# A change to a kernel

A Trainium2 kernel in raw Bass. Each change is traced through the code before it is run; then its result is given, and at the end why.

## The inputs

From the reference program:

~~~python
D_MODEL = 1024
BATCH = 1
SEQ = 256
DEPTH = 1
HEAD_DIM_A = 64
N_HEADS_A = 8
WIDTH_A = N_HEADS_A * HEAD_DIM_A
DILATED_BRANCHES = ((128, 1), (512, 4), (2048, 16))
N_HEADS_B = 8
QK_NOPE_DIM = 64
QK_ROPE_DIM = 32
V_HEAD_DIM = 64
QK_HEAD_DIM_B = QK_NOPE_DIM + QK_ROPE_DIM
Q_LORA_RANK = 768
KV_LORA_RANK = 256
WIDTH_B = N_HEADS_B * V_HEAD_DIM
ROPE_THETA = 10000.0
MIX_WIDTH = WIDTH_A + WIDTH_B
D_FF = 4 * D_MODEL
REL_BUCKETS = 32
REL_MAX_DIST = 2048
Q_BLOCK = 128
EPS = 1e-6
IN_SPLITS = (WIDTH_A, WIDTH_A, WIDTH_A, Q_LORA_RANK, KV_LORA_RANK, QK_ROPE_DIM)
IN_WIDTH = sum(IN_SPLITS)
DEPTH_2 = 2
PLE_DIM = 256
N_HEADS = 16
HEAD_DIM = 64
ATT_DIM = N_HEADS * HEAD_DIM
NSA_KV_HEADS = 4
NSA_KV_DIM = NSA_KV_HEADS * HEAD_DIM
CMP_BLOCK = 32
CMP_STRIDE = 16
CMP_HIDDEN = 256
SEL_BLOCK = 64
SEL_TOPN = 16
WINDOW = 512
NSA_Q_BLOCK = 64
NSA_PROJ = ATT_DIM + 6 * NSA_KV_DIM + 3 * N_HEADS
MOBA_KV_HEADS = 4
MOBA_KV_DIM = MOBA_KV_HEADS * HEAD_DIM
MOBA_BLOCK = 256
def setup_inputs(seed=0):
    out = dict(first_inputs(seed))
    for name, value in second_inputs(seed + 1).items():
        if name != "x":
            out[name + "_2"] = value
    return out
def setup_inputs(seed=0):
    import zlib
    import numpy as np
    out = dict(_drawn_inputs(seed))
    spreads = {}
    factors = {'qnorm_a_g': 4.199,
     'knorm_a_g': 4.011,
     'cq_norm_g': 5.852,
     'ckv_norm_g': 3.437,
     'qnorm_b_g': 3.586,
     'knorm_b_g': 3.232,
     'ln_ple_2': 5.016,
     'a_q_norm_2': 6.274,
     'a_k_norm_2': 4.851,
     'a_ck_pos_2': 7.173,
     'kv_norm_2': 3.31,
     'k_norm_shared_2': 5.31,
     'b_q_norm_2': 5.324,
     'moe_b_group_2': 6.15,
     'moe_b_expert_2': 3.996}
    for name, (base, spread) in spreads.items():
        noise = np.random.default_rng([zlib.crc32(name.encode()), seed]).standard_normal(out[name].shape)
        drawn = base * np.exp(spread * noise) if base else spread * noise
        out[name] = jnp.asarray(drawn.astype(out[name].dtype))
    for name, factor in factors.items():
        out[name] = (out[name] * factor).astype(out[name].dtype)
    return out
~~~

## The kernel

This version passes the check below. Parts that the changes do not touch are left out, as marked.

~~~python
import math
import numpy as np
TOKENS, TILES, P = 256, 2, 128
D_MODEL, KB = 1024, 8
HEADS_A, DIM_A = 8, 64
Q_RANK, KV_RANK, NOPE, ROPE = 768, 256, 64, 32
DIM_B = NOPE + ROPE
IN_WIDTH = 3 * HEADS_A * DIM_A + Q_RANK + KV_RANK + ROPE
NSA_WIDTH = 1024 + 6 * 256 + 48
HEADS, KV_HEADS, DIM = 16, 4, 64
N_CMP, CMP_PAD = 15, 16
EXPERTS, GROUPS, PER_GROUP = 32, 4, 8
SPAN = 384
MASKED = -1e30
EPS = 1e-6
# ... lines 16 to 22 stand in the diff
                      ("onehot", SPAN), ("log_count", SPAN), ("inv_freq", 16), ("neg_slope", 16), ("neg_steep", 16),
                      ("rank4", 4)):
    TABLE[_name] = (_at, _width)
    _at += _width
# ... lines 27 to 29 left out
for _name, _width in (("place", SORTED), ("before", 128), ("ones", 128), ("first", 64), ("bounds", 64), ("expert", 32),
                      ("rank", 32), ("edge", EXTRA), ("extra", EXTRA), ("slot", SORT_TILES), ("tile", SORT_TILES)):
# ... lines 32 to 37 left out
        at, width = ROUTE[name]
# ... lines 39 to 63 left out
        at, width = TABLE[name]
# ... lines 65 to 92 left out
def build_program(nc, a, out):
# ... lines 94 to 97 left out
    ALU, ACT, AX = mybir.AluOpType, mybir.ActivationFunctionType, mybir.AxisListType
    ds = bass.ds
# ... lines 100 to 102 left out
    def sem(name):
        return ctx.enter_context(nc.semaphore(name))
    bank = ctx.enter_context(nc.psum_tensor("bank", [P, 8, 512], F32))
    region = -(-nc.sbuf_base // 32) * 32
# ... lines 107 to 109 left out
    toep = sb("toep", [P, HEADS_A, SPAN])
    h = sb("h", [P, TILES, D_MODEL])
    rows_at = -(-nc.sbuf_base // 32) * 32
    rows = sb("rows", [P, TILES, D_MODEL])
    second_at = -(-nc.sbuf_base // 32) * 32
    second = sb("second", [P, 2048])
    x_high_at = -(-nc.sbuf_base // 32) * 32
    x_high = sb("x_high", [P, KB, TOKENS], F32R)
    arena_at = -(-nc.sbuf_base // 32) * 32
    arena = sb("arena", [P, 8320])
    work_at = -(-nc.sbuf_base // 32) * 32
# ... lines 121 to 127 left out
    weight_parts = nc.alloc_sbuf_tensor_at("weight_parts", [P, PAIRS, 2, SLOT], F32R,
                                           offset=region + SLOTS * SLOT * 4)
# ... lines 130 to 134 left out
    kv_high = nc.alloc_sbuf_tensor_at("kv_high", [P, KB, TOKENS], F32R, offset=second_at)
    kv_low = nc.alloc_sbuf_tensor_at("kv_low", [P, KB, TOKENS], F32R, offset=mix_at)
    HIGH, LOW = 0, 1
    value_banks = bank[:, 6:8, :].rearrange("p t (h x d) -> p t h x d", h=4, x=2)
    def const(name, n=P):
        at, width = TABLE[name]
        return table[0:n, at:at + width]
    ident = const("ident")
    proj = arena[:, 0:2 * 2624].rearrange("p (t n) -> p t n", t=TILES)
    qb = arena[:, 5248:6784].rearrange("p (t n) -> p t n", t=TILES)
    kb = arena[:, 6784:8320].rearrange("p (t n) -> p t n", t=TILES)
# ... lines 146 to 160 stand in the diff
    gains = {}
    for name in ("norm_mix_g", "norm_ffn_g", "ln_mix0", "ln_ffn0", "ln_ple0", "kv_norm", "ln_mix1", "ln_ffn1",
                 "ln_ple1"):
        gains[name] = sb(f"gain_{name}", [P, KB])
# ... lines 165 to 175 left out
    def turned_heads(at, n, d):
        return ring[0:d, SLOTS * SLOT + at * TOKENS:SLOTS * SLOT + (at + n) * TOKENS].rearrange("p (h n) -> p h n", h=n)
    def turned_keys(at):
        return ring[:, SLOTS * SLOT + at * TOKENS:SLOTS * SLOT + (at + 8) * TOKENS].rearrange(
# ... lines 180 to 185 stand in the diff
    share = sb("share", [P, 8])
# ... lines 187 to 192 stand in the diff
    spare = toep[:, :, :].rearrange("p h n -> p (h n)")
    blocks = [spare[:, at:at + 1024].rearrange("p (j g n) -> p j g n", j=16, g=KV_HEADS) for at in (0, 2048)]
    cmp_hid = spare[:, 1024:1280].rearrange("p (i c n) -> p i c n", i=2, c=2)
    cmp_kv = spare[0:CMP_PAD, 1280:1792].rearrange("p (i g d) -> p i g d", i=2, g=KV_HEADS)
    cmp_rows = spare[0:CMP_PAD, 1280:1792]
    cmp_sq = spare[0:CMP_PAD, 1792:2048].rearrange("p (g d) -> p g d", g=KV_HEADS)
    hid_rows = second[0:64, 0:512].rearrange("p (i n) -> p i n", i=2)
# ... lines 200 to 203 left out
    own_values = ring[:, SLOTS * SLOT + 24 * TOKENS:SLOTS * SLOT + 28 * TOKENS].rearrange("p (o n) -> p o n", o=2)
    gates = sb("gates", [P, TILES, HEADS, 3])
    rt = sb("rt", [P, TILES, 256])
    cw = sb("cw", [P, TILES, EXPERTS])
    routes = sb("routes", [P, ROUTE_WIDTH])
    chosen = sb("chosen", [P, TILES, EXPERTS])
    picks = sb("picks", [P, 2, TILES, EXPERTS])
    slot_of = sb("slot_of", [P, 2, TILES])
    counts = sb("counts", [EXPERTS, P])
    bounds = sb("bounds", [P, 2, EXPERTS])
    home = sb("home", [P, EXPERTS])
    steps_i = sb("steps_i", [P, EXPERTS + EXTRA], mybir.dt.int32)
    home_w = sb("home_w", [P, EXPERTS])
    extra_w = sb("extra_w", [P, EXTRA])
    strays = sb("strays", [P, EXTRA])
    scratch = probT[:, :, :].rearrange("p a n -> p (a n)")
    silus, hids, hidTs = (junk[:, 256 * i:256 * i + 256].rearrange("p (b n) -> p b n", b=2) for i in range(3))
    toep_dram = nc.dram_tensor("toep_dram", [HEADS_A * P * SPAN], F32).ap()
    x_loaded, table_loaded, small_loaded, stored = (
        sem(n) for n in ("x_loaded", "table_loaded", "small_loaded", "stored"))
    landed = [sem(f"landed{i}") for i in range(SLOTS)]
    in_landed = [sem(f"in_landed{i}") for i in range(RAW)]
    down_landed = [sem(f"down_landed{i}") for i in range(RAW)]
    weights_high, weights_split = sem("weights_high"), sem("weights_split")
    x_split, x_high_made = sem("x_split"), sem("x_high_made")
    in_high, in_split, down_high, down_split = (sem(n) for n in ("in_high", "in_split", "down_high", "down_split"))
    cleared = sem("cleared")
    squares_summed, roots_taken, rooted = (sem(n) for n in ("squares_summed", "roots_taken", "rooted"))
    turned, act_turned, dve_turned = sem("turned"), sem("act_turned"), sem("dve_turned")
    lin_made, act_took, dve_took = sem("lin_made"), sem("act_took"), sem("dve_took")
    squared, sums_ready, scale_ready = sem("squared"), sem("sums_ready"), sem("scale_ready")
    dve_step, pool_step, mix_step = sem("dve_step"), sem("pool_step"), sem("mix_step")
    bias_row_made, bias_row_ready = sem("bias_row_made"), sem("bias_row_ready")
    gains_scaled = sem("gains_scaled")
    pos_turned, pos_ready = sem("pos_turned"), sem("pos_ready")
    toep_spread, toep_ready = sem("toep_spread"), sem("toep_ready")
    angle_ready, sines_ready, latent_ready = sem("angle_ready"), sem("sines_ready"), sem("latent_ready")
    dve_scaled, pool_scaled = sem("dve_scaled"), sem("pool_scaled")
    scores_made, biased, maxed, probs_made, probs_turned, probT_ready, values_made, mixed = (
        sem(n) for n in ("scores_made", "biased", "maxed", "probs_made", "probs_turned", "probT_ready", "values_made",
                         "mixed"))
    OPEN = 2
    c_scores, c_scored, c_shifted, c_exped, c_probs, c_turned, cT_ready, c_values, c_taken = (
        sem(n) for n in ("c_scores", "c_scored", "c_shifted", "c_exped", "c_probs", "c_turned", "cT_ready",
                         "c_values", "c_taken"))
    keys_cleared = sem("keys_cleared")
    spread_made, own_ready = sem("spread_made"), sem("own_ready")
    doubled, cmp_turned, blocks_made, cmp_hid_made, gelu_done = (
        sem(n) for n in ("doubled", "cmp_turned", "blocks_made", "cmp_hid_made", "gelu_done"))
    cmp_out_made, cmp_rows_ready, kc_turned, kcT_ready, gates_ready = (
        sem(n) for n in ("cmp_out_made", "cmp_rows_ready", "kc_turned", "kcT_ready", "gates_ready"))
    blocks_cleared, hid_turned, hid_kept = sem("blocks_cleared"), sem("hid_turned"), sem("hid_kept")
    acc_cleared = sem("acc_cleared")
    logits_made, shifted, exped, cw_ready = (sem(n) for n in ("logits_made", "shifted", "exped", "cw_ready"))
    chosen_made, counted, counts_ready, slots_made, place_made = (
        sem(n) for n in ("chosen_made", "counted", "counts_ready", "slots_made", "place_made"))
    gathered, sorted_ready, shares_made, steps_ready, masks_ready = (
        sem(n) for n in ("gathered", "sorted_ready", "shares_made", "steps_ready", "masks_ready"))
# ... lines 262 to 269 stand in the diff
    embed_landed, embed_made, embed_taken = (sem(n) for n in ("embed_landed", "embed_made", "embed_taken"))
    gated, ple_done = sem("gated"), sem("ple_done")
    chunks = []
    last_user = [None] * SLOTS
# ... lines 274 to 279 left out
        at = next_place[0]
# ... lines 281 to 301 left out
    def expert_units():
        layer = len(unit_at) - 1
        unit_at.append(len(chunks))
        per = UNIT // SLOT
        waits = [[u for u in last_user[per * q:per * (q + 1)] if u] for q in range(DEPTH)]
# ... lines 307 to 319 left out
    def linear(w, k, n_cols, operand, dest, kind, norm=None, norm_part=0):
        jobs = []
        wide = [512] * (n_cols // 512)
# ... lines 323 to 358 left out
    def turn(source, k, dests):
        jobs = []
        view = source.rearrange("p t (c k) -> p t k c", k=k)
        for j in range(0, k, 2):
            engines = ("act", "dve") if len(dests[0]) == 3 else (("act", "dve")[len(turns) % 2],)
# ... lines 364 to 372 left out
        for engine in ("act", "dve"):
# ... lines 374 to 481 left out
    def core(heads_here, at, gate=None, add=False):
# ... lines 483 to 522 left out
    def wait_small(eng):
        eng.wait_ge(small_loaded, 16 * len(small))
    def wait_table(eng):
        eng.wait_ge(table_loaded, 32)
# ... lines 527 to 537 left out
    def dve_link(dve, ins):
        dve_steps[0] += 1
        ins.then_inc(dve_step, 1)
        dve.wait_ge(dve_step, dve_steps[0])
# ... lines 542 to 554 left out
        for i, (src, dest, _, r) in enumerate(n["parts"]):
# ... lines 556 to 570 left out
    def take_turn(eng, jobs, engine):
        for j in jobs:
            if engine not in j["counts"]:
                continue
            eng.wait_ge(turned, j["m"] + 1)
            b = 4 + j["m"] % 4
            split = len(j["dests"][0]) == 3
            if split and engine == "dve":
                eng.wait_ge(act_turned, j["counts"]["act"])
# ... lines 580 to 626 left out
    def wait_turned(eng, jobs):
        for engine, s in (("act", act_turned), ("dve", dve_turned)):
            n = max((j["counts"].get(engine, 0) for j in jobs), default=0)
            if n:
                eng.wait_ge(s, n)
# ... lines 632 to 638 left out
                        pe.wait_ge(took_sem(before["engine"]), before["took"])
# ... lines 640 to 648 left out
    def split(eng, number, engine):
# ... lines 650 to 652 left out
        high, low = (weight_parts[:, number % PAIRS, w, 0:n] for w in (HIGH, LOW))
        if engine == "act":
            eng.wait_ge(*x["chunk"]["landed"])
            if number >= PAIRS:
                eng.wait_ge(lin_made, splits[number - PAIRS]["made"])
            if x["stage"] and (number < PAIRS or splits[number - PAIRS]["stage"] < x["stage"]):
                eng.wait_ge(*stage_done(x["stage"]))
            nc.scalar.copy(high, raw_weights).then_inc(weights_high, 1)
        else:
            eng.wait_ge(weights_high, number + 1)
            nc.vector.tensor_tensor(low, raw_weights, high, ALU.subtract).then_inc(weights_split, 1)
    def split_first(eng, jobs, engine, lo=0, hi=PAIRS):
        first = jobs[0]["splits"][0]
        for number in range(first + lo, min(first + hi, jobs[0]["end"] + 1)):
            split(eng, number, engine)
    def take_linear(eng, jobs, engine):
        for group in zip(jobs[0::2], jobs[1::2]):
# ... lines 670 to 672 left out
            for j in group:
                if j["engine"] != engine:
                    continue
                eng.wait_ge(lin_made, j["made"])
                if j["rooted"]:
                    eng.wait_ge(rooted, j["rooted"])
# ... lines 679 to 683 left out
                elif j["rooted"] and engine == "act":
                    nc.scalar.activation(j["dest"], src, ACT.Copy, scale=j["scale"]).then_inc(act_took, 1)
                elif j["rooted"]:
                    nc.vector.tensor_scalar(j["dest"], src, j["scale"], None, ALU.mult).then_inc(dve_took, 1)
                elif engine == "act":
                    nc.scalar.copy(j["dest"], src).then_inc(act_took, 1)
                else:
                    nc.vector.tensor_copy(j["dest"], src).then_inc(dve_took, 1)
    def wait_took(eng, jobs):
        for engine in ("act", "dve"):
            n = max((j["took"] for j in jobs if j["engine"] == engine), default=0)
            if n:
                eng.wait_ge(took_sem(engine), n)
# ... lines 697 to 726 left out
        first, here = s["first"], s["heads"]
# ... lines 728 to 749 left out
    def act_attention(act, s, compressed=False, latent=False):
# ... lines 751 to 761 left out
        def take_probs(n):
# ... lines 763 to 765 left out
            nc.scalar.copy(probT[:, n % 2, :], bank[:, 4 + n % 2, 0:SPAN]).then_inc(probT_ready, 1)
        first, count = s["first"], len(s["heads"])
# ... lines 768 to 779 left out
    def dve_attention(dve, s, compressed=False, latent=False):
        def bias(n, x):
# ... lines 782 to 785 left out
            if x["bias"] == "alibi":
                for t, (lo, hi) in enumerate(((0, P), (P, SPAN))):
                    ins = nc.vector.tensor_tensor_reduce(
# ... lines 789 to 791 left out
                ins.then_inc(biased, 1)
                return
            if x["bias"] == "toep":
                ins = nc.vector.scalar_tensor_tensor(out=to, in0=src, scalar=DIM_A ** -0.5,
                                                     in1=toep[:, x["head"], :], op0=ALU.mult, op1=ALU.add)
            else:
                ins = nc.vector.scalar_tensor_tensor(out=to, in0=src, scalar=DIM_B ** -0.5, in1=const("causal"),
                                                     op0=ALU.mult, op1=ALU.add)
            ins.then_inc(biased, 1)
# ... lines 801 to 804 left out
        def link(ins):
            n_links[0] += 1
            ins.then_inc(mix_step, 1)
            dve.wait_ge(mix_step, n_links[0])
# ... lines 809 to 813 left out
                link(nc.vector.tensor_tensor(share4, share4, gates[:, :, c["at"]:c["at"] + 4, c["gate"]], ALU.mult))
# ... lines 815 to 822 left out
        first, here = s["first"], s["heads"]
# ... lines 824 to 856 left out
    def act_compressed(act):
        act.wait_ge(c_turned, 1)
        nc.scalar.copy(cT[:, :, :].rearrange("p x n -> p (x n)"), bank[:, 0, :]).then_inc(cT_ready, 1)
# ... lines 860 to 866 left out
    def dve_shift_compressed(dve):
# ... lines 868 to 874 left out
        nc.vector.tensor_tensor(rows_, rows_, c_share[:, :].unsqueeze(2).to_broadcast([P, TILES * HEADS, CMP_PAD]),
                                ALU.subtract).then_inc(c_shifted, 1)
# ... lines 877 to 917 left out
        for at in range(RAW):
# ... lines 919 to 935 left out
    def up_at(layer, b):
        slot = b % DEPTH
        return up_landed[slot], 32 * (layer * (BLOCKS // DEPTH) + b // DEPTH + 1)
    def low_at(layer, b):
        slot = b % DEPTH
        return low_landed[slot], 16 * (layer * (BLOCKS // DEPTH) + b // DEPTH + 1)
    def sp_experts(sp, layer):
        gate, up = (a[w][layer].rearrange("e (p k) f -> p e k f", k=KB) for w in ("moe_w_gate_2", "moe_w_up_2"))
        low = a["moe_w_down_2"][layer].rearrange("e p n -> p e n")
        first = BLOCKS * layer
        for b in range(BLOCKS):
            slot = b % DEPTH
# ... lines 948 to 952 left out
            if b < DEPTH:
                for wait in unit_waits[layer + 1][slot]:
                    sp.wait_ge(*wait)
            else:
                sp.wait_ge(ex_up, first + b - DEPTH + 1)
            for q, w in enumerate((gate, up)):
                sp.dma_start(expert_w[:, slot, q * 1024:(q + 1) * 1024].rearrange("p (k n) -> p k n", k=KB).unsqueeze(1),
                             w[:, ds(at, 1)]).then_inc(up_landed[slot], 16)
            if b >= DEPTH:
                sp.wait_ge(ex_down, first + b - DEPTH + 1)
            sp.dma_start(expert_w[:, slot, 2048:3072].unsqueeze(1), low[:, ds(at, 1)]).then_inc(low_landed[slot], 16)
# ... lines 964 to 995 left out
    def act_high_in(act, u, i=0):
        act.wait_ge(in_landed[u % RAW], in_landed_at(u) + i * (BODY // RAW * 16))
        nc.scalar.copy(parts[:, u % 2, HIGH, 0:1024], raw[:, u % RAW, 0:1024]).then_inc(in_high, 1)
    def act_high_down(act, u, i=0):
        act.wait_ge(down_landed[u % RAW], down_landed_at(u) + i * (BODY // RAW * 16))
        act.wait_ge(down_made, OPEN + u - 1 + i * BODY)
        nc.scalar.copy(parts[:, u % 2, HIGH, 2048:3072], raw[:, u % RAW, 2048:3072]).then_inc(down_high, 1)
# ... lines 1003 to 1019 left out
    def dve_low_in(dve, u, i=0):
        dve.wait_ge(in_high, u + 1 + i * BODY)
        nc.vector.tensor_tensor(parts[:, u % 2, LOW, 0:1024], raw[:, u % RAW, 0:1024], parts[:, u % 2, HIGH, 0:1024],
                                ALU.subtract).then_inc(in_split, 1)
    def dve_low_down(dve, u, i=0):
        dve.wait_ge(down_high, u + 1 + i * BODY)
        nc.vector.tensor_tensor(parts[:, u % 2, LOW, 2048:3072], raw[:, u % RAW, 2048:3072],
                                parts[:, u % 2, HIGH, 2048:3072], ALU.subtract).then_inc(down_split, 1)
    def dve_units(dve):
        def step(u, i=0):
# ... lines 1030 to 1036 left out
            nc.vector.tensor_tensor(hid_parts[:, u % 2, LOW, :], rows_here, hid_parts[:, u % 2, HIGH, :],
                                    ALU.subtract).then_inc(hid_ready, 1)
# ... lines 1039 to 1057 left out
    def wait_units_added(eng, s):
        eng.wait_ge(units_added, 4 * (s + 1))
# ... lines 1060 to 1072 left out
    def dve_split_rows(dve, layer):
        r = n_moe[layer]["parts"][0][3]
        for t in range(TILES):
            dve.wait_ge(x_high_made, TILES * layer + t + 1)
            nc.vector.scalar_tensor_tensor(out=low_rows[:, t, :], in0=h[:, t, :], scalar=r["scale"][:, t:t + 1],
                                           in1=high_rows[:, t, :], op0=ALU.mult, op1=ALU.subtract).then_inc(x_split, 1)
    def table_of(name, n=P):
        at, width = ROUTE[name]
        return routes[0:n, at:at + width]
# ... lines 1082 to 1099 left out
    def act_embed(act, layer):
        for t in range(TILES):
            for half in range(2):
                act.wait_ge(embed_made, 4 * layer + 2 * t + half + 1)
                nc.scalar.copy(ple_y[:, t, half * 512:(half + 1) * 512], bank[:, 4 + 2 * t + half, :]).then_inc(
                    embed_taken, 1)
    def pe_places(pe, layer):
# ... lines 1107 to 1111 left out
        nc.tensor.matmul(bank[:, 2, 0:64], table_of("before"), chosen[:, :, :].rearrange("p t e -> p (t e)"), start=True,
                         stop=False, skip_group_check=True)
        nc.tensor.matmul(bank[:, 2, 32:64], table_of("ones"), chosen[:, 0, :], start=False, stop=False,
                         skip_group_check=True)
        pe.wait_ge(counts_ready, layer + 1)
        nc.tensor.matmul(bank[:, 2, 0:64], counts[:, :], table_of("first", EXPERTS), start=False, stop=True,
                         skip_group_check=True)
        nc.tensor.matmul(bank[:, 2, 64:128], counts[:, :], table_of("bounds", EXPERTS), start=True, stop=True,
                         skip_group_check=True).then_inc(slots_made, 1)
    def pe_gather(pe, layer):
        pe.wait_ge(x_high_made, TILES * (layer + 1))
        pe.wait_ge(place_made, layer + 1)
# ... lines 1124 to 1130 stand in the diff
            pe.wait_ge(x_split, TILES * (layer + 1))
            for k in range(4 * half, 4 * half + 4):
                for t in range(TILES):
                    mm = nc.tensor.matmul(bank[:, k % 4 + 4, :], by_chunk(low_rows, t)[:, k, :], place[:, t, :],
                                          start=False, stop=t == 1)
                mm.then_inc(gathered, 1)
    def pe_shares(pe, layer):
        pe.wait_ge(cw_ready, layer + 1)
        for q in range(SORT_TILES):
            for t in range(TILES):
                mm = nc.tensor.matmul(bank[:, 3, q * EXPERTS:(q + 1) * EXPERTS],
                                      place[:, t, q * P:(q + 1) * P].bitcast(F32), cw[:, t, :], start=t == 0,
                                      stop=t == 1)
        mm.then_inc(shares_made, 1)
    def pe_flip_places(pe, layer):
        for q in range(SORT_TILES):
            for t in range(TILES):
                mm = nc.tensor.transpose(bank[:, q // 2, (q % 2) * 256 + t * P:(q % 2) * 256 + (t + 1) * P],
                                         place[:, t, q * P:(q + 1) * P].bitcast(F32), ident)
        mm.then_inc(place_flipped, 1)
# ... lines 1151 to 1199 stand in the diff
                pe.wait_ge(ex_kept, first + b - 1)
            nc.tensor.transpose(bank[:, 6 + b % 2, 0:P], hids[:, b % 2, :], ident).then_inc(ex_turned, 1)
        def low(b):
            pe.wait_ge(*low_at(layer, b))
            pe.wait_ge(ex_kept, first + b + 1)
            if b >= 2:
                pe.wait_ge(ex_added, first + b - 1)
            for half in range(2):
                mm = nc.tensor.matmul(bank[:, 2 * (b % 2) + half, :], hidTs[:, b % 2, :],
# ... lines 1209 to 1226 stand in the diff
            for half in range(2):
                nc.tensor.matmul(bank[:, 2 * t + half, :], place_turned[:, 0, t * P:(t + 1) * P].bitcast(F32),
                                 acc[:, half * 512:(half + 1) * 512], start=True, stop=False)
        for q in range(1, SORT_TILES):
            pe.wait_ge(acc_split, (SORT_TILES - 1) * layer + q)
            for t in range(TILES):
                for half in range(2):
                    for x in (acc_high, acc_low):
                        mm = nc.tensor.matmul(bank[:, 2 * t + half, :], place_turned[:, q, t * P:(t + 1) * P],
                                              x[:, q, half * 512:(half + 1) * 512], start=False,
                                              stop=q == SORT_TILES - 1 and x is acc_low)
        mm.then_inc(down_made, 1)
    def dve_experts(dve, layer):
        v = nc.vector
        first = BLOCKS * layer
        def hid(b):
            dve.wait_ge(ex_silu, first + b + 1)
            if b >= 2:
                dve.wait_ge(ex_turned, first + b - 1)
# ... lines 1246 to 1252 stand in the diff
                share_of = extra_w[:, b - EXPERTS:b - EXPERTS + 1]
            here = acc[:, ds(at, D_MODEL)]
            dve.wait_ge(ex_down, first + b + 1)
            if b:
# ... lines 1257 to 1268 stand in the diff
                            ALU.subtract).then_inc(acc_split, 1)
        dve.wait_ge(down_made, OPEN + UNITS + layer + 1)
        for t in range(TILES):
            for half in range(2):
                cols = h[:, t, half * 512:(half + 1) * 512]
                v.tensor_tensor(cols, cols, bank[:, 2 * t + half, :], ALU.add).then_inc(units_added, 1)
    def act_route(act, layer):
        act.wait_ge(counted, layer + 1)
        nc.scalar.copy(counts[:, :], bank[0:EXPERTS, 1, 0:1].to_broadcast([EXPERTS, P])).then_inc(counts_ready, 1)
# ... lines 1278 to 1283 stand in the diff
            dve_link(dve, ins)
        def c1(at):
            return rt[:, :, at]
        def wide(x, n):
            return x.unsqueeze(2).to_broadcast([P, TILES, n])
        scale = n_moe[layer]["parts"][0][3]["scale"]
        dve.wait_ge(logits_made, layer + 1)
        for t in range(TILES):
            link(v.scalar_tensor_tensor(out=rt[:, t, 0:36], in0=bank[:, t, 0:36], scalar=scale[:, t:t + 1],
                                        in1=route_b[:, layer, :], op0=ALU.mult, op1=ALU.add))
        link(v.tensor_reduce(c1(36), rt[:, :, 0:4], AX.X, ALU.max))
        groups, experts = rt[:, :, 0:4], rt[:, :, 4:36].rearrange("p t (g j) -> p t g j", g=4)
# ... lines 1296 to 1302 left out
        link(v.tensor_scalar(rt[:, :, 48:52], rt[:, :, 44:48], -MASKED, MASKED, ALU.mult, ALU.add))
        allowed, second_best = rt[:, :, 64:96], rt[:, :, 128:160]
        link(v.tensor_tensor(allowed.rearrange("p t (g j) -> p t g j", g=4), experts,
                             rt[:, :, 48:52].unsqueeze(3).to_broadcast([P, TILES, 4, 8]), ALU.add))
        link(v.tensor_reduce(c1(46), allowed, AX.X, ALU.max))
        first_best(allowed, c1(46), EXPERTS, table_of("rank"), picks[:, 0])
        link(v.scalar_tensor_tensor(out=second_best, in0=picks[:, 0], scalar=2 * MASKED, in1=allowed, op0=ALU.mult,
                                    op1=ALU.add))
        link(v.tensor_reduce(c1(56), second_best, AX.X, ALU.max))
        first_best(second_best, c1(56), EXPERTS, table_of("rank"), picks[:, 1])
        v.tensor_tensor(chosen[:, :, :], picks[:, 0], picks[:, 1], ALU.add).then_inc(chosen_made, 1)
# ... lines 1314 to 1319 stand in the diff
                             bank[:, 2, 0:64].rearrange("p (t e) -> p t e", t=TILES).unsqueeze(1).to_broadcast(
                                 [P, 2, TILES, EXPERTS]), ALU.mult))
        link(v.tensor_reduce(slot_of[:, :, :], product, AX.X, ALU.add))
        for t in range(TILES):
            last = v.tensor_scalar(place[:, t, :], table_of("place"), slot_of[:, 0, t:t + 1], None, ALU.is_equal)
        link(last)
        for t in range(TILES):
            last = v.scalar_tensor_tensor(out=place[:, t, :], in0=table_of("place"), scalar=slot_of[:, 1, t:t + 1],
                                          in1=place[:, t, :], op0=ALU.is_equal, op1=ALU.add)
# ... lines 1329 to 1331 left out
        starts, ends = bounds[:, 0, :], bounds[:, 1, :]
        link(v.tensor_scalar(home[:, :], starts, 128.0, None, ALU.is_ge))
        for edge in (256.0, 384.0):
            link(v.scalar_tensor_tensor(out=home[:, :], in0=starts, scalar=edge, in1=home[:, :], op0=ALU.is_ge,
                                        op1=ALU.add))
        link(v.tensor_copy(steps_i[:, 0:EXPERTS], home[:, :]))
        def over(x, n):
            return x.unsqueeze(1).to_broadcast([P, n, EXPERTS])
        def along(name, n):
            return table_of(name).unsqueeze(2).to_broadcast([P, n, EXPERTS])
        in0, in1 = (scratch[:, i * 128:i * 128 + 96].rearrange("p (x e) -> p x e", x=EXTRA) for i in (0, 1))
        v.tensor_tensor(in0, over(starts, EXTRA), along("edge", EXTRA), ALU.is_lt)
        link(v.tensor_tensor(in1, over(ends, EXTRA), along("edge", EXTRA), ALU.is_gt))
        link(v.tensor_tensor(in0, in0, in1, ALU.mult))
# ... lines 1346 to 1374 stand in the diff
        pe_turn(pe, t_moe[layer])
        pe_route(pe, layer)
        pe_embed(pe, layer)
        pe_places(pe, layer)
        pe.wait_ge(embed_taken, 4 * (layer + 1))
# ... lines 1380 to 1386 stand in the diff
        pe_turn(pe, t_ple[layer])
        wait_turned(pe, t_ple[layer])
        pe_linear(pe, l_gate[layer])
    def act_moe_and_ple(act, layer):
        take_turn(act, t_embed[layer], "act")
        take_turn(act, t_moe[layer], "act")
# ... lines 1393 to 1400 stand in the diff
        take_turn(act, t_ple[layer], "act")
        split_first(act, l_gate[layer], "act", 2)
        wait_units_added(act, layer + 1)
        act_norm(act, n_ple[layer])
# ... lines 1405 to 1439 left out
    def _(sp):
# ... lines 1441 to 1460 left out
    def _(pool):
        steps = [0]
        def link(ins):
            steps[0] += 1
            ins.then_inc(pool_step, 1)
            pool.wait_ge(pool_step, steps[0])
        g = nc.gpsimd
        cleared_keys = [0]
        def clear_keys(keys):
            for x in range(2):
                lo = 64 - 64 * x
                g.memset(keys[lo:lo + 64, x].rearrange("p g r n -> p (g r n)"), 0.0).then_inc(keys_cleared, 1)
# ... lines 1473 to 1480 left out
        pool.dma_start(toep_dram.rearrange("(h p n) -> h p n", h=HEADS_A, p=P),
                       bias_row[:, :].unsqueeze(1).to_broadcast([HEADS_A, P, SPAN])).then_inc(toep_spread, 16)
# ... lines 1483 to 1538 left out
    def _(pe):
# ... lines 1540 to 1663 left out
    def _(act):
        def squares(dest, src, last=False):
            ins = nc.scalar.activation(dest, src, ACT.Square)
            if last:
                ins.then_inc(squared, 1)
# ... lines 1669 to 1741 left out
        for i in range(2):
            act.wait_ge(hid_turned, i + 1)
            nc.scalar.copy(cmp_hid[:, i].rearrange("p c n -> p (c n)"), bank[:, 2 * i + 1, 0:128]).then_inc(hid_kept, 1)
# ... lines 1745 to 1789 left out
    def _(dve):
        v = nc.vector
        def link(ins):
            dve_link(dve, ins)
# ... lines 1794 to 1828 left out
        link(v.scalar_tensor_tensor(out=rope[:, 3], in0=rope[:, 4], scalar=-1.0, in1=rope[:, 4], op0=ALU.mult,
                                    op1=ALU.max))
# ... lines 1831 to 1877 left out
        for i in range(2):
            dve.wait_ge(cmp_turned, i + 1)
            for gr in range(4):
                for half in range(2):
                    lo = 64 * half
# ... lines 1883 to 1903 left out
        v.tensor_reduce(r_kc["sum"], cmp_sq[:, :, :], AX.X, ALU.add).then_inc(sums_ready, 1)
# ... lines 1905 to 1986 left out
~~~

## The check

Each version is built for the chip and then run in the instruction-level simulator with its race detector on. The run must end, and the outputs must be finite and agree with the reference within bounds. A version can fail by a data race, a semaphore race, a deadlock, NaN or inf, wrong values, a read of memory that it has not written, or a refusal by the build. The simulator fills memory that was never written with NaN and refuses most reads of bytes that still belong to an earlier tile.

## Change 1, to the kernel above

~~~diff
--- before.py
+++ after.py
@@ -16,7 +16,7 @@
 SLOTS, SLOT, PAIRS = 8, 1024, 4
 UNITS, RAW, UNIT = 32, 3, 3072
 SORTED, SORT_TILES, EXTRA = 512, 4, 3
-BLOCKS, DEPTH = EXPERTS + EXTRA, 7
+BLOCKS, DEPTH = EXPERTS + EXTRA, 5
 TABLE = {}
 _at = 0
 for _name, _width in (("ident", 128), ("dist", SPAN), ("causal", SPAN), ("cmp_dist", 32), ("cmp_valid", 32), ("spread", 128), ("own", 8),
@@ -146,15 +146,18 @@
     kvb = second[:, :].rearrange("p (t n) -> p t n", t=TILES)
     moba_q = arena[:, 0:2048].rearrange("p (t n) -> p t n", t=TILES)
     moba_kv = arena[:, 2048:3072].rearrange("p (t n) -> p t n", t=TILES)
-    ple_y = second[:, :].rearrange("p (t n) -> p t n", t=TILES)
+    ple_y = toep[:, :, :].rearrange("p h n -> p (h n)")[:, 1024:3072].rearrange("p (t n) -> p t n", t=TILES)
     embed_w = arena[:, 0:2048].rearrange("p (k n) -> p k n", k=2)
     ple_gate = arena[:, 2048:4096].rearrange("p (t n) -> p t n", t=TILES)
     ple_tmp = arena[:, 4096:6144].rearrange("p (t n) -> p t n", t=TILES)
     expert_w = nc.alloc_sbuf_tensor_at("expert_w", [P, DEPTH, UNIT], F32, offset=region)
     place = nc.alloc_sbuf_tensor_at("place", [P, TILES, SORTED], F32R, offset=work_at)
-    place_turned = nc.alloc_sbuf_tensor_at("place_turned", [P, SORT_TILES, TOKENS], F32R, offset=rows_at)
-    sorted_x = arena[:, 0:KB * SORTED].rearrange("p (k n) -> p k n", k=KB)
-    block_x = nc.alloc_sbuf_tensor_at("block_x", [P, 2, KB, P], F32, offset=x_high_at)
+    expert_low = nc.alloc_sbuf_tensor_at("expert_low", [P, DEPTH, UNIT], F32R, offset=region)
+    expert_high = nc.alloc_sbuf_tensor_at("expert_high", [P, 2, 2048], F32R, offset=region + DEPTH * UNIT * 4)
+    block_high = nc.alloc_sbuf_tensor_at("block_high", [P, 2, KB, P], F32R, offset=x_high_at)
+    block_low = nc.alloc_sbuf_tensor_at("block_low", [P, 2, KB, P], F32R, offset=work_at + 4096)
+    sorted_high = nc.alloc_sbuf_tensor_at("sorted_high", [P, KB, SORTED], F32R, offset=arena_at)
+    sorted_low = nc.alloc_sbuf_tensor_at("sorted_low", [P, KB, SORTED], F32R, offset=rows_at)
     acc = arena[:, KB * SORTED:KB * SORTED + SORT_TILES * D_MODEL]
     acc_high = nc.alloc_sbuf_tensor_at("acc_high", [P, SORT_TILES, D_MODEL], F32R, offset=arena_at)
     acc_low = nc.alloc_sbuf_tensor_at("acc_low", [P, SORT_TILES, D_MODEL], F32R, offset=arena_at + KB * SORTED * 4)
@@ -180,6 +183,7 @@
             "p (x g r n) -> p x g r n", x=2, g=2, r=2)
     logit = work[:, 0:1536].rearrange("p (h n) -> p h n", h=4)
     prob = work[:, 1536:3072].rearrange("p (h n) -> p h n", h=4)
+    probT_at = -(-nc.sbuf_base // 32) * 32
     probT = sb("probT", [P, 2, SPAN])
     neg_max = sb("neg_max", [P, 4, 2])
     total = sb("total", [P, 2, 8])
@@ -187,6 +191,7 @@
     part = sb("part", [P, 8, 64])
     rope = sb("rope", [P, 8, TILES, 16])
     posf = sb("posf", [P, TILES])
+    place_turned = nc.alloc_sbuf_tensor_at("place_turned", [P, SORT_TILES, TOKENS], F32R, offset=probT_at + 2048)
     rope_tmp = rows[:, 1, 0:512].rearrange("p (x h d) -> p x h d", x=4, h=8)
     rope_k = sb("rope_k", [P, TILES, ROPE])
     bias_row = mix[0:HEADS_A, 0, 0:SPAN]
@@ -262,8 +267,10 @@
     place_flipped, place_kept, acc_zeroed = sem("place_flipped"), sem("place_kept"), sem("acc_zeroed")
     up_landed = [sem(f"up_landed{i}") for i in range(DEPTH)]
     low_landed = [sem(f"low_landed{i}") for i in range(DEPTH)]
-    ex_copied, ex_up, ex_silu, ex_hid, ex_turned, ex_kept, ex_down, ex_added = (
-        sem(n) for n in ("ex_copied", "ex_up", "ex_silu", "ex_hid", "ex_turned", "ex_kept", "ex_down", "ex_added"))
+    sorted_split, ex_cast, ex_split = sem("sorted_split"), sem("ex_cast"), sem("ex_split")
+    ex_copied, ex_copied_low = sem("ex_copied"), sem("ex_copied_low")
+    ex_up, ex_silu, ex_hid, ex_turned, ex_kept, ex_down, ex_added = (
+        sem(n) for n in ("ex_up", "ex_silu", "ex_hid", "ex_turned", "ex_kept", "ex_down", "ex_added"))
     acc_rounded, acc_split = sem("acc_rounded"), sem("acc_split")
     hid_made, bent, hid_scaled, hid_high, hid_ready, down_made, units_added = (
         sem(n) for n in ("hid_made", "bent", "hid_scaled", "hid_high", "hid_ready", "down_made", "units_added"))
@@ -1124,7 +1131,7 @@
         for half in range(2):
             for k in range(4 * half, 4 * half + 4):
                 if half:
-                    pe.wait_ge(sorted_ready, KB * layer + k - 3)
+                    pe.wait_ge(sorted_split, KB * layer + k - 3)
                 for t in range(TILES):
                     nc.tensor.matmul(bank[:, k % 4 + 4, :], by_chunk(high_rows, t)[:, k, :], place[:, t, :],
                                      start=t == 0, stop=False)
@@ -1151,49 +1158,82 @@
     def act_sort(act, layer):
         for k in range(KB):
             act.wait_ge(gathered, KB * layer + k + 1)
-            nc.scalar.activation(sorted_x[:, k, :], bank[:, 4 + k % 4, :], ACT.Copy,
+            nc.scalar.activation(sorted_high[:, k, :], bank[:, 4 + k % 4, :], ACT.Copy,
                                  scale=gains[f"ln_ffn{layer}"][:, k:k + 1]).then_inc(sorted_ready, 1)
-        act.wait_ge(sorted_ready, KB * (layer + 1))
-    def act_block_x(act, layer, b):
-        if b < EXPERTS:
-            at = act.value_load(steps_i[0:1, b:b + 1], min_val=0, max_val=SORT_TILES - 1) * P
-        else:
-            at = (b - EXPERTS + 1) * P
-        nc.scalar.copy(block_x[:, b % 2], sorted_x[:, :, ds(at, P)]).then_inc(ex_copied, 1)
+    def dve_sort(dve, layer):
+        for k in range(KB):
+            dve.wait_ge(sorted_ready, KB * layer + k + 1)
+            nc.vector.scalar_tensor_tensor(out=sorted_low[:, k, :], in0=bank[:, 4 + k % 4, :],
+                                           scalar=gains[f"ln_ffn{layer}"][:, k:k + 1], in1=sorted_high[:, k, :],
+                                           op0=ALU.mult, op1=ALU.subtract).then_inc(sorted_split, 1)
+    def half_of(w, j):
+        return w.rearrange("p (q k n) -> p q k n", q=2, k=KB)[:, :, 4 * j:4 * j + 4, :]
+    def act_cast_expert(act, layer, b):
+        act.wait_ge(*up_at(layer, b))
+        if b >= 2:
+            act.wait_ge(ex_up, BLOCKS * layer + b - 1)
+        for j in range(2):
+            nc.scalar.copy(half_of(expert_high[:, b % 2, :], j),
+                           half_of(expert_w[:, b % DEPTH, 0:2048], j)).then_inc(ex_cast, 1)
+    def dve_split_expert(dve, layer, b, halves=(0, 1)):
+        for j in halves:
+            dve.wait_ge(ex_cast, 2 * (BLOCKS * layer + b) + j + 1)
+            nc.vector.tensor_tensor(half_of(expert_low[:, b % DEPTH, 0:2048], j),
+                                    half_of(expert_w[:, b % DEPTH, 0:2048], j),
+                                    half_of(expert_high[:, b % 2, :], j), ALU.subtract).then_inc(ex_split, 1)
+    def tiles_of(eng, b):
+        _, tiles = nc.values_load_multi_w_load_instructions(steps_i[0:1, b:b + 8], engines=[eng.engine], min_val=0,
+                                                            max_val=SORT_TILES - 1)
+        return tiles
     def act_experts(act, layer):
         first = BLOCKS * layer
         act.wait_ge(steps_ready, layer + 1)
-        act_block_x(act, layer, 0)
-        act_block_x(act, layer, 1)
+        tiles = []
+        def copy_x(b):
+            if b < EXPERTS and b % 8 == 0:
+                tiles.extend(tiles_of(act, b))
+            at = tiles[b] * P if b < EXPERTS else (b - EXPERTS + 1) * P
+            nc.scalar.copy(block_high[:, b % 2], sorted_high[:, :, ds(at, P)]).then_inc(ex_copied, 1)
+        act.wait_ge(sorted_ready, KB * (layer + 1))
+        copy_x(0)
+        copy_x(1)
         act.wait_ge(place_flipped, layer + 1)
         for half in range(2):
             nc.scalar.copy(place_turned[:, 2 * half:2 * half + 2, :].rearrange("p q n -> p (q n)"),
                            bank[:, half, :]).then_inc(place_kept, 1)
+        def keep(b):
+            act.wait_ge(ex_turned, first + b + 1)
+            nc.scalar.copy(hidTs[:, b % 2, :], bank[:, 6 + b % 2, 0:P]).then_inc(ex_kept, 1)
         for b in range(BLOCKS):
             act.wait_ge(ex_up, first + b + 1)
             nc.scalar.activation(silus[:, b % 2, :], bank[:, 4 + b % 2, 0:P], ACT.Silu).then_inc(ex_silu, 1)
+            if b:
+                keep(b - 1)
             if b + 2 < BLOCKS:
-                act_block_x(act, layer, b + 2)
-            act.wait_ge(ex_turned, first + b + 1)
-            nc.scalar.copy(hidTs[:, b % 2, :], bank[:, 6 + b % 2, 0:P]).then_inc(ex_kept, 1)
+                act_cast_expert(act, layer, b + 2)
+                copy_x(b + 2)
+        keep(BLOCKS - 1)
         for q in range(1, SORT_TILES):
             if q == 1:
                 act.wait_ge(ex_added, first + BLOCKS)
             nc.scalar.copy(acc_high[:, q, :], acc[:, q * D_MODEL:(q + 1) * D_MODEL]).then_inc(acc_rounded, 1)
     def pe_experts(pe, layer):
         first = BLOCKS * layer
-        def gate_up(b, lo, hi):
-            if lo == 0:
-                pe.wait_ge(*up_at(layer, b))
-                pe.wait_ge(ex_copied, first + b + 1)
-                if b >= 2:
-                    pe.wait_ge(ex_hid, first + b - 1)
-            w = expert_w[:, b % DEPTH, 0:2048].rearrange("p (q k n) -> p k q n", q=2, k=KB)
-            for k in range(lo, hi):
-                mm = nc.tensor.matmul(bank[:, 4 + b % 2, 0:256].rearrange("p (q n) -> p q n", q=2), block_x[:, b % 2, k, :],
-                                      w[:, k], start=k == 0, stop=k == KB - 1)
-            if hi == KB:
-                mm.then_inc(ex_up, 1)
+        def gate_up(b):
+            pe.wait_ge(ex_copied, first + b + 1)
+            pe.wait_ge(ex_copied_low, first + b + 1)
+            if b >= 2:
+                pe.wait_ge(ex_hid, first + b - 1)
+            high, low = (w.rearrange("p (q k n) -> p k q n", q=2, k=KB)
+                         for w in (expert_high[:, b % 2, :], expert_low[:, b % DEPTH, 0:2048]))
+            for k in range(KB):
+                if k % 4 == 0:
+                    pe.wait_ge(ex_split, 2 * (first + b) + k // 4 + 1)
+                for n, (x, w) in enumerate(((block_high, high), (block_high, low), (block_low, high))):
+                    mm = nc.tensor.matmul(bank[:, 4 + b % 2, 0:256].rearrange("p (q n) -> p q n", q=2),
+                                          x[:, b % 2, k, :], w[:, k], start=k == 0 and n == 0,
+                                          stop=k == KB - 1 and n == 2)
+            mm.then_inc(ex_up, 1)
         def turn_hid(b):
             pe.wait_ge(ex_hid, first + b + 1)
             if b >= 2:
@@ -1209,18 +1249,16 @@
                                       expert_w[:, b % DEPTH, 2048 + half * 512:2048 + (half + 1) * 512], start=True,
                                       stop=True)
             mm.then_inc(ex_down, 1)
-        for b in range(BLOCKS):
-            gate_up(b, 0, 4)
-            if b:
+        for b in range(BLOCKS + 2):
+            if b < BLOCKS:
+                gate_up(b)
+            if 1 <= b <= BLOCKS:
                 turn_hid(b - 1)
-            gate_up(b, 4, KB)
-            if b == 1:
+            if b == 2:
                 pe.wait_ge(masks_ready, layer + 1)
                 pe.wait_ge(place_kept, 2 * (layer + 1))
-            if b:
-                low(b - 1)
-        turn_hid(BLOCKS - 1)
-        low(BLOCKS - 1)
+            if b >= 2:
+                low(b - 2)
     def pe_combine(pe, layer):
         pe.wait_ge(ex_added, BLOCKS * (layer + 1))
         for t in range(TILES):
@@ -1246,7 +1284,7 @@
             v.tensor_tensor(hids[:, b % 2, :], silus[:, b % 2, :], bank[:, 4 + b % 2, P:2 * P], ALU.mult).then_inc(ex_hid, 1)
         def add(b):
             if b < EXPERTS:
-                at = dve.value_load(steps_i[0:1, b:b + 1], min_val=0, max_val=SORT_TILES - 1) * D_MODEL
+                at = tiles[b] * D_MODEL
                 share_of = home_w[:, b:b + 1]
             else:
                 at = (b - EXPERTS + 1) * D_MODEL
@@ -1257,12 +1295,30 @@
                 dve.wait_ge(ex_added, first + b)
             v.scalar_tensor_tensor(out=here, in0=bank[:, 2 * (b % 2):2 * (b % 2) + 2, :].rearrange("p b n -> p (b n)"),
                                    scalar=share_of, in1=here, op0=ALU.mult, op1=ALU.add).then_inc(ex_added, 1)
+        tiles = []
+        def copy_x(b):
+            if b < EXPERTS and b % 8 == 0:
+                tiles.extend(tiles_of(dve, b))
+            at = tiles[b] * P if b < EXPERTS else (b - EXPERTS + 1) * P
+            if b >= 2:
+                dve.wait_ge(ex_up, first + b - 1)
+            v.tensor_copy(block_low[:, b % 2], sorted_low[:, :, ds(at, P)]).then_inc(ex_copied_low, 1)
+        dve.wait_ge(sorted_split, KB * (layer + 1))
+        copy_x(0)
+        copy_x(1)
+        dve_split_expert(dve, layer, 1)
+        dve_masks(dve, layer)
         dve.wait_ge(acc_zeroed, layer + 1)
         for b in range(BLOCKS):
             hid(b)
-            if b:
-                add(b - 1)
-        add(BLOCKS - 1)
+            if b + 2 < BLOCKS:
+                copy_x(b + 2)
+            if b >= 3:
+                add(b - 3)
+            if b + 2 < BLOCKS:
+                dve_split_expert(dve, layer, b + 2)
+        for b in range(BLOCKS - 3, BLOCKS):
+            add(b)
         for q in range(1, SORT_TILES):
             dve.wait_ge(acc_rounded, (SORT_TILES - 1) * layer + q)
             v.tensor_tensor(acc_low[:, q, :], acc[:, q * D_MODEL:(q + 1) * D_MODEL], acc_high[:, q, :],
@@ -1278,6 +1334,42 @@
         act.wait_ge(shifted, layer + 1)
         nc.scalar.activation(rt[:, :, 168:173], rt[:, :, 160:165], ACT.Exp).then_inc(exped, 1)
         nc.scalar.preload_act_table(ACT.Silu)
+    def dve_masks(dve, layer):
+        v = nc.vector
+        def link(ins):
+            dve_link(dve, ins)
+        def c1(at):
+            return rt[:, :, at]
+        def wide(x, n):
+            return x.unsqueeze(2).to_broadcast([P, TILES, n])
+        def over(x, n):
+            return x.unsqueeze(1).to_broadcast([P, n, EXPERTS])
+        def along(name, n):
+            return table_of(name).unsqueeze(2).to_broadcast([P, n, EXPERTS])
+        starts, ends = bounds[:, 0, :], bounds[:, 1, :]
+        dve.wait_ge(exped, layer + 1)
+        link(v.tensor_reduce(c1(37), rt[:, :, 168:172], AX.X, ALU.add))
+        link(v.scalar_tensor_tensor(out=c1(38), in0=c1(172), scalar=1.0, in1=c1(37), op0=ALU.add, op1=ALU.mult))
+        link(v.reciprocal(c1(57), c1(38)))
+        link(v.tensor_tensor(c1(58), c1(57), c1(172), ALU.mult))
+        by_first, by_second = rt[:, :, 176:208], rt[:, :, 208:240]
+        v.tensor_tensor(by_first, picks[:, 0], wide(c1(57), EXPERTS), ALU.mult)
+        link(v.tensor_tensor(by_second, picks[:, 1], wide(c1(58), EXPERTS), ALU.mult))
+        v.tensor_tensor(cw[:, :, :], by_first, by_second, ALU.add).then_inc(cw_ready, 1)
+        in0, in1 = (scratch[:, 256 + i * 128:384 + i * 128].rearrange("p (q e) -> p q e", q=SORT_TILES) for i in (0, 1))
+        v.tensor_tensor(in0, over(starts, SORT_TILES), along("slot", SORT_TILES), ALU.is_le)
+        link(v.tensor_tensor(in1, over(ends, SORT_TILES), along("slot", SORT_TILES), ALU.is_gt))
+        link(v.tensor_tensor(in0, in0, in1, ALU.mult))
+        dve.wait_ge(shares_made, layer + 1)
+        link(v.tensor_tensor(in0, in0, bank[:, 3, 0:128].rearrange("p (q e) -> p q e", q=SORT_TILES), ALU.mult))
+        link(v.tensor_tensor(in1, over(home[:, :], SORT_TILES), along("tile", SORT_TILES), ALU.is_equal))
+        link(v.tensor_tensor(in1, in1, in0, ALU.mult))
+        link(v.tensor_reduce(home_w[:, :], in1.rearrange("p q e -> p e q"), AX.X, ALU.add))
+        in1 = scratch[:, 0:96].rearrange("p (x e) -> p x e", x=EXTRA)
+        link(v.tensor_tensor(in1, over(home[:, :], EXTRA), along("extra", EXTRA), ALU.is_lt))
+        link(v.tensor_tensor(in1, in1, in0[:, 1:SORT_TILES, :], ALU.mult))
+        v.tensor_reduce(extra_w[:, :], in1, AX.X, ALU.add).then_inc(masks_ready, 1)
+        dve.wait_ge(masks_ready, layer + 1)
     def dve_route(dve, layer):
         v = nc.vector
         def link(ins):
@@ -1314,6 +1406,7 @@
         link(v.tensor_tensor(rt[:, :, 160:164], groups, wide(c1(36), 4), ALU.subtract))
         v.tensor_tensor(c1(164), c1(56), c1(46), ALU.subtract).then_inc(shifted, 1)
         dve.wait_ge(chosen_made, layer + 1)
+        dve_split_expert(dve, layer, 0, (0,))
         dve.wait_ge(slots_made, layer + 1)
         product = scratch[:, 0:128].rearrange("p (a t e) -> p a t e", a=2, t=TILES)
         link(v.tensor_tensor(product, picks[:, :, :, :],
@@ -1346,29 +1439,8 @@
         link(v.tensor_tensor(in0, in0, over(table_of("expert"), EXTRA), ALU.mult))
         link(v.tensor_reduce(strays[:, :], in0, AX.X, ALU.add))
         v.tensor_copy(steps_i[:, EXPERTS:EXPERTS + EXTRA], strays[:, :]).then_inc(steps_ready, 1)
-        dve.wait_ge(exped, layer + 1)
-        link(v.tensor_reduce(c1(37), rt[:, :, 168:172], AX.X, ALU.add))
-        link(v.scalar_tensor_tensor(out=c1(38), in0=c1(172), scalar=1.0, in1=c1(37), op0=ALU.add, op1=ALU.mult))
-        link(v.reciprocal(c1(57), c1(38)))
-        link(v.tensor_tensor(c1(58), c1(57), c1(172), ALU.mult))
-        by_first, by_second = rt[:, :, 176:208], rt[:, :, 208:240]
-        v.tensor_tensor(by_first, picks[:, 0], wide(c1(57), EXPERTS), ALU.mult)
-        link(v.tensor_tensor(by_second, picks[:, 1], wide(c1(58), EXPERTS), ALU.mult))
-        v.tensor_tensor(cw[:, :, :], by_first, by_second, ALU.add).then_inc(cw_ready, 1)
-        in0, in1 = (scratch[:, 256 + i * 128:384 + i * 128].rearrange("p (q e) -> p q e", q=SORT_TILES) for i in (0, 1))
-        v.tensor_tensor(in0, over(starts, SORT_TILES), along("slot", SORT_TILES), ALU.is_le)
-        link(v.tensor_tensor(in1, over(ends, SORT_TILES), along("slot", SORT_TILES), ALU.is_gt))
-        link(v.tensor_tensor(in0, in0, in1, ALU.mult))
-        dve.wait_ge(shares_made, layer + 1)
-        link(v.tensor_tensor(in0, in0, bank[:, 3, 0:128].rearrange("p (q e) -> p q e", q=SORT_TILES), ALU.mult))
-        link(v.tensor_tensor(in1, over(home[:, :], SORT_TILES), along("tile", SORT_TILES), ALU.is_equal))
-        link(v.tensor_tensor(in1, in1, in0, ALU.mult))
-        link(v.tensor_reduce(home_w[:, :], in1.rearrange("p q e -> p e q"), AX.X, ALU.add))
-        in1 = scratch[:, 0:96].rearrange("p (x e) -> p x e", x=EXTRA)
-        link(v.tensor_tensor(in1, over(home[:, :], EXTRA), along("extra", EXTRA), ALU.is_lt))
-        link(v.tensor_tensor(in1, in1, in0[:, 1:SORT_TILES, :], ALU.mult))
-        v.tensor_reduce(extra_w[:, :], in1, AX.X, ALU.add).then_inc(masks_ready, 1)
-        dve.wait_ge(masks_ready, layer + 1)
+        dve_split_expert(dve, layer, 0, (1,))
+        dve_sort(dve, layer)
     def pe_moe_and_ple(pe, layer):
         pe_turn(pe, t_embed[layer])
         wait_took(pe, l_nsa_o if layer == 0 else l_moba_o)
@@ -1380,7 +1452,6 @@
         pe_gather(pe, layer)
         pe_shares(pe, layer)
         pe_flip_places(pe, layer)
-        pe.wait_ge(sorted_ready, KB * (layer + 1))
         pe_experts(pe, layer)
         pe_combine(pe, layer)
         wait_units_added(pe, layer + 1)
@@ -1393,8 +1464,10 @@
         act_norm(act, n_moe[layer])
         nc.scalar.preload_act_table(ACT.Exp)
         act_split_rows(act, layer)
+        act_cast_expert(act, layer, 0)
         act_embed(act, layer)
         act_route(act, layer)
+        act_cast_expert(act, layer, 1)
         act_sort(act, layer)
         act_experts(act, layer)
         split_first(act, l_gate[layer], "act", 0, 2)
~~~

### Trace

1. The hunks in order.
- `DEPTH` 7 to 5: expert slots, `up_landed`, `low_landed`, the ring waits.
- `ple_y` moves from `second` to `toep` floats 1024:3072. `expert_low`, `expert_high`, `block_high`, `block_low`, `sorted_high` and `sorted_low` are added as F32R views at fixed offsets.
- `probT_at` is added; `place_turned` moves to `probT_at + 2048`.
- Semaphores `sorted_split`, `ex_cast`, `ex_split`, `ex_copied_low` are added.
- `pe_gather` half 1 waits on `sorted_split`.
- `act_sort`, `dve_sort`, `act_cast_expert`, `dve_split_expert`, `tiles_of`: banks 4 to 7 and the expert slots.
- `act_experts`, `pe_experts`, `dve_experts` are re-pipelined; three F32R products per k replace one F32 product.
- The tail of `dve_route` becomes `dve_masks`, called from `dve_experts`.
- `pe_moe_and_ple` loses a `sorted_ready` wait; `act_moe_and_ple` gains casts 0 and 1.

2. Sizes. `expert_w` was 7*12288 = 86016 bytes. Now it is 5*12288 = 61440 and `expert_high` adds 2*8192 = 16384, ending at 77824. `block_high` is 8192 bytes, as is `x_high`. `place` takes 4096 bytes of `work`; `block_low` takes 4096..12288, and `work` holds at least 3072 floats. `sorted_low` is 16384 bytes and covers `rows` and `second`, 8192 each. The new views fit these ranges.

3. `place_turned` is 4096 bytes, from 2048 to 6144 after `probT_at`. `probT` ends at 3072, `part` near 5248, `rope` near 6272, so the view covers the end of `probT`, `neg_max`, `total`, `share`, `part` and most of `rope`. Does live scratch lie beneath? `dve_masks` uses `scratch` floats 256:512 and 0:96, at most byte 2048, where `place_turned` begins. `rope` holds the sines of the first program. The printed second-program code never reads it, though its whole text is not shown. Closed as far as printed.

4. `ple_y` in `toep`: floats 1024:3072 overlap `cmp_hid`, `cmp_kv` and `blocks[1]`, all of NSA attention. `act_embed` follows the MoE norm, which needs the attention output. The old place had to leave, since `sorted_low` covers `second`. Closed.

5. Does `sorted_low` overwrite a gather source? `dve_sort` writes k = 0 while PE still reads `low_rows` for k = 1..7 and `high_rows` for k = 4..7. Neither can be in `second`: the old `ple_y` lived there through the gather. Whether one is in `rows` stands in lines left out. The old `place_turned` in `rows` was written after the gather, so it does not settle this. It stays an unseen risk.

6. Gather and sort. For k = 0..3 ACT reads bank 4+k, increments `sorted_ready`; DVE then reads the same bank and increments `sorted_split`. ACT is by then on another bank. PE at k = 4 waits `sorted_split >= 8*layer+1` before `start=True` on bank 4; DVE's increment follows ACT's read, so both readers are done. At k = 7 the value is 4 and bank 7 is free. No bank collision.

7. Order before the experts. DVE after `chosen_made` waits `ex_cast` 1. ACT issues cast 0 before `act_embed` and waits only for the slot's DMA, so DVE's wait is met. DVE waits `slots_made`, which needs `counts_ready` from `act_route`; that needs only PE's `counted`. ACT's cast 1 waits only for a landed slot, then `act_sort` starts. PE's `pe_shares` waits `cw_ready`, now issued after `dve_sort`. `pe_gather` comes earlier on PE, so the sort can finish. DVE's split of block 1 waits `ex_cast` 4, complete before `act_sort`. `dve_masks` waits `exped` and then `shares_made`; PE reaches both. No cycle.

8. Landed counts: BLOCKS // DEPTH = 7 exactly. Block 34 in layer 0 uses slot 4 and waits 32*7 = 224; layer 1 block 0 waits 32*8 = 256. SP issues block 5 into slot 0 after `ex_up` 1, which follows PE's last read of `expert_low[0]`; its down part waits `ex_down` 1. Both agree with slots of period 5.

9. First trips. PE runs gate 0, gate 1, turn 0, gate 2, turn 1, low 0. Gate 0 needs both block copies and `ex_split` 1 then 2. Turn 0 needs hid 0, which needs silu 0. ACT trip 0 has no keep; it casts 2 after `ex_up` 1 and copies block 2. DVE trip 0 performs hid 0, copy 2, split 2. Gate 2 is fed. ACT trip 1 performs silu 1 and keep 0 after `ex_turned` 1. Low 0 then has `ex_kept` 1, after `masks_ready` and `place_kept`, so banks 0 and 1, and bank 3 at low 1, are free.

10. Middle trip, PE 5: gate 5 needs split 5, in DVE trip 3 after `add(0)`, which needs low 0 from PE trip 2. It also needs `ex_hid` 4. Low 3 needs `ex_added` 2, from DVE trip 4: hid 4 needs `ex_up` 5, then `add(1)` needs `ex_down` 2 from PE trip 3. All lie behind PE's position. Last trips: low 33 needs `ex_added` 32, met by `add(31)` in DVE trip 34; low 34 needs 33, met by `add(32)`, which needs `ex_down` 33 from PE trip 34. No deadlock.

11. Two-deep buffers. `expert_high[b%2]` is rewritten after `ex_up` of b-2; PE waited for both `ex_split` halves there, so DVE's reads are ordered too. `block_low` waits `first + b - 1`, the same block. ACT's `block_high` copy of b+2 follows its wait on `ex_up` b+1. `silus[b%2]` follows `ex_up` b, which waited for hid b-2. `hidTs[b%2]` is rewritten after `ex_turned` b+1; turn b is issued after low b-2, and the Trainium skill (TensorE: Matmul & The Clock Gate) says matmuls complete in program order. Closed.

12. The split is in place: DVE reads `expert_w` and writes the same bytes as `expert_low`, after ACT's cast of that half. Input and output coincide exactly rather than partly, and a `tensor_tensor` has no two-port mode in the Trainium skill (VectorE: DVE Perf Modes). The down part at 2048:3072 stays F32 and untouched. The three products reuse the accumulating bank with one start and one stop.

13. Register loads. `tiles_of(24)` reads `steps_i` 24:32, inside 35 columns. DVE's load follows `sorted_split`, raised by DVE instructions after the `steps_i` writes; that skill calls VectorE strict FIFO. ACT's load follows `steps_ready`. `add(b-3)` uses tiles loaded at or before copy b-3. The helper's name and register use rest on the builder.

14. `expert_high` at 61440..77824 overlaps part of `weight_parts` pair 3. Its last use before the MoE precedes the norm that cast 0 follows. After the experts ACT waits `ex_added` for all 35 blocks before `split_first`. The SP waits for ring reloads with the new last blocks per slot are in lines left out.

15. Weighing: waits, banks and buffers close. The riskiest new access is `dve_sort`'s write of `sorted_low` over `rows` during the gather, with the place of `high_rows` unseen; the bank part is closed by `pe.wait_ge(sorted_split, KB * layer + k - 3)`. No printed line shows a fault. The forecast is a pass, with a data race as the main alternative.

Verdict before the run: it passes the check (chance of passing: 71 in 100).

### Result

The version passed the check. It also gave the right result on a Trainium2 chip.

## Why change 1 passed

A near version read memory that it had not written, or went out of bounds:

~~~text
RuntimeError: Attempt to read data for sbuf tensor h (id: 9) accessed memory that's potentially conflicting with
  - sorted_low_63 (line 161, 
~~~

From that version to this one:

~~~diff
--- before.py
+++ after.py
@@ -147,5 +147,5 @@
     moba_q = arena[:, 0:2048].rearrange("p (t n) -> p t n", t=TILES)
     moba_kv = arena[:, 2048:3072].rearrange("p (t n) -> p t n", t=TILES)
-    ple_y = second[:, :].rearrange("p (t n) -> p t n", t=TILES)
+    ple_y = toep[:, :, :].rearrange("p h n -> p (h n)")[:, 1024:3072].rearrange("p (t n) -> p t n", t=TILES)
     embed_w = arena[:, 0:2048].rearrange("p (k n) -> p k n", k=2)
     ple_gate = arena[:, 2048:4096].rearrange("p (t n) -> p t n", t=TILES)
@@ -153,5 +153,4 @@
     expert_w = nc.alloc_sbuf_tensor_at("expert_w", [P, DEPTH, UNIT], F32, offset=region)
     place = nc.alloc_sbuf_tensor_at("place", [P, TILES, SORTED], F32R, offset=work_at)
-    place_turned = nc.alloc_sbuf_tensor_at("place_turned", [P, SORT_TILES, TOKENS], F32R, offset=rows_at)
     expert_low = nc.alloc_sbuf_tensor_at("expert_low", [P, DEPTH, UNIT], F32R, offset=region)
     expert_high = nc.alloc_sbuf_tensor_at("expert_high", [P, 2, 2048], F32R, offset=region + DEPTH * UNIT * 4)
@@ -159,6 +158,5 @@
     block_low = nc.alloc_sbuf_tensor_at("block_low", [P, 2, KB, P], F32R, offset=work_at + 4096)
     sorted_high = nc.alloc_sbuf_tensor_at("sorted_high", [P, KB, SORTED], F32R, offset=arena_at)
-    sorted_low = nc.alloc_sbuf_tensor_at("sorted_low", [P, KB, SORTED], F32R,
-                                         offset=region + DEPTH * UNIT * 4 + 2 * 2048 * 4)
+    sorted_low = nc.alloc_sbuf_tensor_at("sorted_low", [P, KB, SORTED], F32R, offset=rows_at)
     acc = arena[:, KB * SORTED:KB * SORTED + SORT_TILES * D_MODEL]
     acc_high = nc.alloc_sbuf_tensor_at("acc_high", [P, SORT_TILES, D_MODEL], F32R, offset=arena_at)
@@ -186,4 +184,5 @@
     logit = work[:, 0:1536].rearrange("p (h n) -> p h n", h=4)
     prob = work[:, 1536:3072].rearrange("p (h n) -> p h n", h=4)
+    probT_at = -(-nc.sbuf_base // 32) * 32
     probT = sb("probT", [P, 2, SPAN])
     neg_max = sb("neg_max", [P, 4, 2])
@@ -193,4 +192,5 @@
     rope = sb("rope", [P, 8, TILES, 16])
     posf = sb("posf", [P, TILES])
+    place_turned = nc.alloc_sbuf_tensor_at("place_turned", [P, SORT_TILES, TOKENS], F32R, offset=probT_at + 2048)
     rope_tmp = rows[:, 1, 0:512].rearrange("p (x h d) -> p x h d", x=4, h=8)
     rope_k = sb("rope_k", [P, TILES, ROPE])
~~~

The new split operands need space that holds nothing live. `sorted_low` is 8*512*4 = 16384 bytes. The near version put it at `region + DEPTH * UNIT * 4 + 2 * 2048 * 4`, bytes 77824 to 94208 from `region`. Its message names `h` and `sorted_low`: those bytes run past `toep` into the residual stream, which `dve_experts` still adds to at the end of the layer. Which read of `h` tripped is not printed.

`offset=rows_at` prevents this: `rows` and `second`, 8192 bytes each, hold it. That forces out `place_turned`, now at `probT_at + 2048`, and `ple_y`, now in `toep` floats 1024:3072.

The bounds follow from the runs. The old `expert_w` ended at 86016 without hitting `h`; the near `sorted_low` ended at 94208 and hit it. So `h` starts between, and `toep`, 12288 bytes just below it, starts at 73728 or later. `ple_y` begins 4096 bytes on, at 77824 or later, where `expert_high` ends. Seven slots would have reached 86016 and covered it; `DEPTH` 5 prevents that.

The deciding rule comes from the message and code: a raw offset allocation reserves nothing, so overlapping live tensors conflict. The waits also hold: `pe.wait_ge(sorted_split, KB * layer + k - 3)` frees each bank after both readers. The chip run was right; the near placement on the chip is not run.

The trace in hindsight. The forecast was right. One clause of step 7 is false: it says that PE reaches both `exped` and `shares_made`, but ACT raises `exped` in `act_route`, and PE raises only `shares_made`. ACT does so before `act_sort`, so the conclusion of no cycle stands. Step 2 placed `sorted_low` over `rows` and `second`, and steps 6 and 9 to 11 closed the banks and two-deep buffers. What the trace left out is the near version's risk: it never asked where `toep` and `h` lie relative to `expert_high`, which ends at 77824, or whether the moved `ple_y` stays clear of it. Step 5 rested on the left-out place of `high_rows`, step 13 on the builder's load helper, and step 14 on left-out SP waits. The passing run shows no conflict from any of them in the simulator, and the chip gave the right result.

To carry over. When buffers placed by raw offset are moved or resized, write each byte range from a common base, including the neighbours beyond the region, and check every buffer displaced by the move against the new ranges.
